# A change to a kernel

A Trainium2 kernel in raw Bass. Each change is traced through the code before it is run; then its result is given, and at the end why.

## The inputs

From the reference program:

~~~python
D_MODEL = 1024
BATCH = 1
SEQ = 1024
DEPTH = 1
MIX_WIDTH = D_MODEL
PLE_DIM = 256
DA_WIDTH = MIX_WIDTH // 2
DA_HEADS = 4
DA_V_DIM = DA_WIDTH // DA_HEADS
DA_HEAD_DIM = DA_V_DIM // 2
ROT_DIM = DA_HEAD_DIM // 4
ROPE_THETA = 500000.0
Q_BLOCK = 128
HG_WIDTH = MIX_WIDTH - DA_WIDTH
HG_HEADS = 4
HG_KEY_DIM = HG_WIDTH // HG_HEADS
HG_VAL_DIM = HG_WIDTH // HG_HEADS
CHUNK = 64
D_FF = 2816
CONV_WIDTH = 3
EPS = 1e-6
IN_SPLIT_SIZES = (
    DA_HEADS * 2 * DA_HEAD_DIM,
    DA_HEADS * 2 * DA_HEAD_DIM,
    DA_HEADS * DA_V_DIM,
    HG_HEADS * HG_KEY_DIM,
    HG_HEADS * HG_KEY_DIM,
    HG_HEADS * HG_KEY_DIM,
    HG_HEADS * HG_VAL_DIM,
    HG_HEADS * HG_VAL_DIM,
)
IN_COLS = sum(IN_SPLIT_SIZES)
IN_SPLIT_POINTS = tuple(int(c) for c in np.cumsum(IN_SPLIT_SIZES)[:-1])
HEAD_DIM = 64
CONV_HEADS = 4
ATTN_HEADS = 8
SGU_HEADS = 4
CONV_W = CONV_HEADS * HEAD_DIM
ATTN_W = ATTN_HEADS * HEAD_DIM
SGU_W = SGU_HEADS * HEAD_DIM
D_MIX = CONV_W + ATTN_W + SGU_W
def setup_inputs(seed=0):
    out = dict(first_inputs(seed))
    for name, value in second_inputs(seed + 1).items():
        if name != "x":
            out[name + "_2"] = value
    return out
def setup_inputs(seed=0):
    import zlib
    import numpy as np
    out = dict(_drawn_inputs(seed))
    spreads = {}
    factors = {'lam_q1': 64.0,
     'hg_lb_gamma': 3.104,
     'ffn_conv_b': 5.149,
     'norm_ple_g': 6.537,
     'q_norm_g_2': 5.144,
     'k_norm_g_2': 7.132,
     'sgu_norm_g_2': 6.376,
     'sgu_b_2': 4.696,
     'norm3_g_2': 36.358}
    for name, (base, spread) in spreads.items():
        noise = np.random.default_rng([zlib.crc32(name.encode()), seed]).standard_normal(out[name].shape)
        drawn = base * np.exp(spread * noise) if base else spread * noise
        out[name] = jnp.asarray(drawn.astype(out[name].dtype))
    for name, factor in factors.items():
        out[name] = (out[name] * factor).astype(out[name].dtype)
    return out
~~~

## The kernel

This version passes the check below. Parts that the changes do not touch are left out, as marked.

~~~python
import itertools
from contextlib import ExitStack
import numpy as np
import concourse.bass as bass
from concourse import mybir
F32 = mybir.dt.float32
F32R = mybir.dt.float32r
I32 = mybir.dt.int32
ALU = mybir.AluOpType
ACT = mybir.ActivationFunctionType
AX_X = mybir.AxisListType.X
P = 128
T = 1024
HALF = 512
KT = 8
# ... lines 16 to 22 left out
HEADS = 4
LEVELS = 7
EPS = 1e-6
# ... lines 26 to 48 left out
U_OUTH = U_OUT + KT
U_PLE = U_OUTH + KT
U_SB = U_PLE + KT
U_CV = U_SB + 3 * HEADS
U_SV = U_CV + 3
U_CV1 = U_SV + 2
U_SU = U_CV1 + 3
U_OUT2 = U_SU + 2
U_PLE2 = U_OUT2 + KT
# ... lines 58 to 62 left out
N_PLE = N_FFN + 1
N_FIN = N_PLE + 1
N_1 = N_FIN + 1
N_QK = N_1 + 1
N_SG = N_QK + HEADS
# ... lines 68 to 75 stand in the diff
H_MIX, H_PLE, H_1, H_3 = range(0, 4 * KT, KT)
E_A22, E_S1, E_S3, E_A11, E_S2, E_A12, E_S4 = range(7)
B_OF = ("T4", "T1", "T3", "B11", "T2", "B21", "B22")
BANK = (0, 1, 2, 3, 4, 3, 4)
BANK_FIRST = (0, 4, 1, 6, 5, 6, 5)
# ... lines 81 to 104 left out
        self.slot = [(order if n < switch else late_order)[n % 4] for n in range(self.entries)]
        self.before = [max([m for m in range(n) if self.slot[m] == self.slot[n]], default=None)
                       for n in range(self.entries)]
# ... lines 108 to 130 left out
    before = 0 if ff is FF1 else FF1.n_pairs + 2 * FF1.groups
# ... lines 132 to 142 left out
def half_no(u, hf):
    return 2 * u + hf + 1
SEGS = [seg for j in range(KT) for seg in
        ([(j, HALF * (j // 4), P * (j % 4 + 1), True)] + ([(j, 0, HALF, False)] if j >= 4 else []))]
NSEG = len(SEGS)
def filling(u0, n, slots, nk=KT, first=0, end=None):
    steps = [(u, hf, k) for u in range(u0, u0 + n) for hf in range(2) for k in range(nk)][first:end]
    return [steps[i * len(steps) // slots:(i + 1) * len(steps) // slots] for i in range(slots)]
def finished(slot, nk=KT):
# ... lines 152 to 154 left out
def da_slots(h):
    if h + 1 < HEADS:
        return filling(*da_fill(h), 3 * KT + 3)
    steps = filling(*da_fill(h), 1)[0]
    return [[steps.pop(0) for _ in range(n)] for n in (1, 1, 0) + (1, 2, 1) * (KT - 1) + (1, 1, 0)]
def da_calm(u):
    h, n = divmod(u - U_DA - 6, 3)
# ... lines 162 to 166 left out
def hg_slots(h):
    steps = filling(*hg_fill(h), 1)[0]
    counts = (5, 6, 3, 3, 2, 3, 2, 4, 2, 1, 2, 1, 2, 3, 2, 2, 2, 3)
    slots = [[steps.pop(0) for _ in range(n)] for n in counts]
    return slots
def out_fill():
    return [[]] * 5 + filling(U_OUT, KT, 2 * LEVELS - 1, HEADS, 0, 51)
def out_bank(j, hf):
    return 6 + hf if j % 2 and j < 6 else hf
# ... lines 176 to 188 stand in the diff
        def at(name, cols, off, dt=F32, parts=P):
            shape = [parts, *cols] if isinstance(cols, tuple) else [parts, cols]
            return nc.alloc_sbuf_tensor_at(name, shape, dt, offset=SBUF_BASE + off)
        def sem(name):
            return ctx.enter_context(nc.semaphore(name))
        KB = 1024
        a_hi = at("a_hi", (KT, T), 0, F32R)
        a_lo = at("a_lo", (KT, T), 32 * KB, F32R)
# ... lines 197 to 200 left out
        w_raw = at("w_raw", (2, T), 160 * KB)
# ... lines 202 to 223 left out
        heads = (cst[:, 24:56], cst[:, 8:40])
# ... lines 225 to 273 left out
        sk = [at("sk_even", (2, T), S0), at("sk_odd", (2, T), 128 * KB)]
        sv = at("sv", T, S0 + 8 * KB)
        svt = at("svt", (KT, P), S0 + 12 * KB)
        sb = at("sb", (4, HALF), S0 + 16 * KB)
        sa = at("sa", (4, HALF), S0 + 24 * KB)
        srem = at("srem", (2, T + 8), S0 + 32 * KB)
# ... lines 280 to 285 stand in the diff
        cp = at("cp", T + 8, S0 + 12 * KB)
        gv = at("gv", (2, T), S0 + 20 * KB)
        gu = at("gu", (2, T), TMP)
        gvt = at("gvt", (2, KT, P), S0 + 48 * KB)
        gw = at("gw", (4, P), S0 + 32 * KB)
        gb = at("gb", (2, P), S0 + 34 * KB)
        gmask = at("gmask", P, S0 + 35 * KB)
        p_raw = [at(f"p_raw{k}", T, S0 + o * KB) for k, o in enumerate((32, 56))]
        e_hi = at("e_hi", (PT, T), S0 + 40 * KB, F32R)
        e_lo_ = [at(f"e_lo_{k}", T, S0 + o * KB, F32R) for k, o in enumerate((32, 56))]
# ... lines 296 to 300 left out
        class Operands:
            def __init__(self, name, places, hidden, squares):
                self.comb = [[at(f"{name}_comb{n}{j}", (4, HALF), pl[n] * KB, F32R) for n in range(2)]
                             for j, pl in enumerate(places)]
# ... lines 305 to 323 left out
        late_sq = [of1.square, of2.square]
        quarter = [w_raw[:, i // 2, i % 2 * HALF:(i % 2 + 1) * HALF] for i in range(4)]
# ... lines 326 to 329 left out
        uv_row = uv[:, :, :].rearrange("p a b -> p (a b)")
        conv = at("conv", T, TMP + 8256 + 4096)
        def ring(tile, r):
            return tile[:, r // 2, r % 2 * HALF:(r % 2 + 1) * HALF]
        ps = ctx.enter_context(nc.psum_tensor("ps", [P, 8, HALF], F32))
# ... lines 335 to 340 stand in the diff
        param_in = sem("param_in")
        w_in = [sem(f"w_in{s}") for s in range(2)]
        w_hi_done = sem("w_hi_done")
        w_split = sem("w_split")
        acc_full = sem("acc_full")
        acc_free = sem("acc_free")
        x_in = [sem(f"x_in{k}") for k in range(KT)]
        x_out = sem("x_out")
# ... lines 349 to 354 left out
        st_sum = sem("st_sum")
        st_var = sem("st_var")
        st_root = sem("st_root")
        st_inv = sem("st_inv")
# ... lines 359 to 364 stand in the diff
        act_step = sem("act_step")
        x_done = sem("x_done")
        xf_ready = sem("xf_ready")
        pos_in = sem("pos_in")
# ... lines 369 to 410 left out
        sq_qk = sem("sq_qk")
        z_mm = sem("z_mm")
        sb_done = sem("sb_done")
        sa_done = sem("sa_done")
# ... lines 415 to 417 left out
        swt_ready = sem("swt_ready")
        so_mm = sem("so_mm")
        so_out = sem("so_out")
# ... lines 421 to 456 left out
        sv_tr = sem("sv_tr")
        sv_ready = sem("sv_ready")
        qk2_ready = sem("qk2_ready")
# ... lines 460 to 468 left out
        def _(sp_):
            sp_.dma_start(vec[:, :], io["vec"]).then_inc(vec_in, 16)
            for k in range(KT):
                sp_.dma_start(x[:, k, :], io["x"][:, k, :]).then_inc(x_in[k], 16)
                if k < 2:
                    sp_.dma_start(w_raw[:, k, :], io["w_mix"][k]).then_inc(w_in[k], 16)
                elif k == 2:
                    sp_.dma_start(posi[:, :], io["pos"]).then_inc(pos_in, 16)
                    sp_.dma_start(cst[:, :], io["cst"]).then_inc(param_in, 16)
                    sp_.dma_start(ident[:, :], io["ident"]).then_inc(param_in, 16)
            sp_.dma_start(swapm[:, :], io["swap"]).then_inc(swap_in, 16)
            def load_mix(u):
                sp_.wait_ge(w_split, u - 1)
                sp_.dma_start(w_raw[:, u % 2, :], io["w_mix"][u]).then_inc(w_in[u % 2], 16)
# ... lines 483 to 511 left out
            def spread_factors(n):
                i = SPREAD.index(n)
                sp_.wait_ge(st_inv, n + 1)
# ... lines 515 to 532 left out
            def weights(name, u0, n, cols=(T, T), first=0, skip=0):
                src = io[name]
                def load(i, s, u):
                    sp_.wait_ge(w_split, u - 1)
                    sp_.dma_start(w_raw[:, s, 0:cols[s]],
                                  src[bass.ds(2 * i + s + skip, 1), :, 0:cols[s]].rearrange("u p n -> (u p) n")
                                  ).then_inc(w_in[s], 16)
                with sp_.Fori(first, n // 2, 1) as i:
                    for s in range(2):
                        load(i, s, u0 + 2 * i + s)
            def load_quarter(ff, name, q, i):
                n = ff.pair0 + q
                if q == 0 and i % 2 and ff.turn == 0:
                    sp_.wait_ge(w_split, U_OUT)
                elif q == 0:
                    sp_.wait_ge(w_split, (U_PLE, U_PLE2)[ff.turn] - 1 + i // 2)
# ... lines 549 to 567 left out
            for k in range(2 * KT):
                u = U_OUT + k
                sp_.wait_ge(w_split, u - 1)
                sp_.dma_start(w_raw[:, u % 2, 0:HALF], io["w_out"][k]).then_inc(w_in[u % 2], 16)
                if k == 0:
                    spread_factors(N_HG + HEADS - 2)
                if k == 1:
                    sp_.wait_ge(acc_full, half_no(U_OUT - 1, 1))
                    for j in range(KT):
                        sp_.dma_start(xpart[j][:, :], io["x"][:, KORD[j], :]).then_inc(x_in[j], 16)
                    load_quarter(FF1, "w_gu", 0, 3)
                    load_quarter(FF1, "w_gu", 0, 1)
            def load_chunk(ff, name, g, c):
# ... lines 581 to 590 left out
                src = io[name][g, :, c * HALF:(c + 1) * HALF]
                if c % 2:
                    sp_.dma_start(quarter[0], src).then_inc(quarter_in[0], 16)
                else:
                    sp_.dma_start(chunk[:, :], src).then_inc(chunk_in, 16)
# ... lines 596 to 605 left out
            def load_p(ff, name, k):
                sp_.wait_ge(f_full, ff.done(ff.n_pairs - 1, E_S1))
                sp_.dma_start(p_raw[k][:, :], io[name][:, k, :]).then_inc(p_in[k], 16)
            def feed_forward_weights(ff, first, second, p_name, emb_name, u0):
# ... lines 610 to 630 left out
                    load_chunk(ff, second, ff.groups - 1, c)
                for h in range(2):
                    load_emb(ff, emb_name, 1, h)
                for u in range(u0, u0 + 2):
                    sp_.wait_ge(e_lo, (ff.emb_entry(1, 1) if u > u0 else ff.down_entry(ff.groups - 1, 3)) + 1)
# ... lines 636 to 642 stand in the diff
            sp_.wait_ge(out_done, 16 * KT)
        @block.gpsimd
        def _(pool):
            pool.memset(der[:, DER["zero"]:DER["zero"] + 1], 0.0).then_inc(der_ready, 1)
            pool.wait_ge(der_ready, 1)
# ... lines 648 to 652 left out
            def split(u0, n, cols=(T, T)):
                def one_unit(u, s, turn, high_there, calm=None):
                    if not high_there:
                        if calm:
                            pool.wait_ge(w_ready, calm[0])
                        pool.wait_ge(w_in[s], 16 * (turn + 1))
                        pool.wait_ge(acc_full, half_no(u - 2, 1))
                        nc.gpsimd.tensor_tensor(w_hi[:, s, 0:cols[s]], w_raw[:, s, 0:cols[s]],
                                                zero.to_broadcast([P, cols[s]]), ALU.add).then_inc(w_hi_done, 1)
# ... lines 662 to 664 left out
                    nc.gpsimd.tensor_tensor(w_lo[:, s, 0:cols[s]], w_raw[:, s, 0:cols[s]],
                                            w_hi[:, s, 0:cols[s]].bitcast(F32), ALU.subtract).then_inc(w_split, 1)
# ... lines 667 to 685 left out
            def lows_and_sums(ff, u0, cols, q):
                for u in range(u0, u0 + KT):
                    s = u % 2
                    pool.wait_ge(w_hi_done, u + 1)
                    nc.gpsimd.tensor_tensor(w_lo[:, s, 0:cols], w_raw[:, s, 0:cols],
                                            w_hi[:, s, 0:cols].bitcast(F32), ALU.subtract).then_inc(w_split, 1)
# ... lines 692 to 700 left out
            def feed_forward(ff, q1, u0):
                tt = nc.gpsimd.tensor_tensor
                def unit_low(u):
                    pool.wait_ge(w_hi_done, u + 1)
                    tt(w_lo[:, u % 2, :], w_raw[:, u % 2, :], w_hi[:, u % 2, :].bitcast(F32),
                       ALU.subtract).then_inc(w_split, 1)
# ... lines 707 to 753 left out
            pool.wait_ge(w_split, U_OUT)
# ... lines 755 to 762 left out
        def _(pe):
            mm = nc.tensor.matmul
            def k_step(u, hf, k, s, hi, lo, nk, bank=None, free=None):
                bank = hf if bank is None else bank
                if k == 0 and hf == 0:
                    pe.wait_ge(w_split, u + 1)
                if k == 0 and free is not None:
                    pe.wait_ge(acc_free, free)
                elif k == 0 and bank == hf and not (isinstance(u, int) and half_no(u, hf) <= 2):
                    pe.wait_ge(acc_free, half_no(u, hf) - 2)
# ... lines 773 to 780 left out
            def gemm_half(u, hf, s, hi, lo, nk, wait_k=None, first=0, end=None):
                for k in range(first, nk if end is None else end):
                    if wait_k:
                        wait_k(k)
                    k_step(u, hf, k, s, hi, lo, nk)
            def fill(slot):
                for u, hf, k in slot:
                    k_step(u, hf, k, u % 2, a_hi, a_lo, KT)
            def fill_out(slot):
                for u, hf, k in slot:
# ... lines 791 to 796 left out
                    k_step(u, hf, k, u % 2, a_hi, a_lo, HEADS, out_bank(j, hf), free)
            def gated_half(u, hf, k):
                if k == 0 and hf == 0:
                    pe.wait_ge(w_split, u + 1)
                if k == 0:
                    pe.wait_ge(acc_free, half_no(u, hf) - (4 if u > U_OUTH else 2))
                bank = 2 * ((u - U_OUTH) % 2) + hf
                cols = slice(hf * HALF, hf * HALF + HALF)
                wh, wl = w_hi[:, u % 2, k * P:(k + 1) * P], w_lo[:, u % 2, k * P:(k + 1) * P]
                mm(ps[:, bank, :], wh, mg_hi[k][:, cols], start=(k == 0), stop=False)
                mm(ps[:, bank, :], wh, mg_lo[k][:, cols], start=False, stop=False)
                last = mm(ps[:, bank, :], wl, mg_hi[k][:, cols], start=False, stop=(k == HEADS - 1))
                if k == HEADS - 1:
                    last.then_inc(acc_full, 1)
            def gemm(u, s, hi, lo, nk, wait_k=None):
                gemm_half(u, 0, s, hi, lo, nk, wait_k)
                gemm_half(u, 1, s, hi, lo, nk)
            def gemm_loop(u0, n, hi, lo, nk, wait_k=None, first=0):
# ... lines 815 to 824 stand in the diff
                pe.wait_ge(st_inv, n + 1)
                for g, bank in enumerate((4, 2)):
                    for r in (0, 2, 1, 3):
                        rows_ = slice(64 * (r // 2), 64 * (r // 2) + 64)
                        for hh in range(2):
                            at_ = 32 * r + 16 * g + 8 * hh
                            last = mm(ps[64 * hh:64 * hh + 64, bank + r // 2, 256 * (r % 2):256 * (r % 2) + 256],
                                      ident[rows_, at_:at_ + 1].to_broadcast([64, 64]), hsm[rows_, :],
                                      start=True, stop=True)
                last.then_inc(st_bc, 1)
            def row_sums(src, first=0, more=False):
                for half, ones in enumerate((lower_rows, upper_rows)):
                    for r in range(4):
                        c = 2 * r + half
                        last = mm(ps[32 * r:32 * r + 32, 7, first:first + P], ones, src[:, c * P:(c + 1) * P],
                                  start=half == 0, stop=half == 1 and not more, skip_group_check=True)
                if more:
                    for r in range(4):
                        last = mm(ps[32 * r:32 * r + 32, 7, first:first + P], guard[:, 32 * r:32 * r + 32],
# ... lines 844 to 849 left out
            def row_bcast(n, bank, src=rsm):
                pe.wait_ge(st_inv, n + 1)
# ... lines 852 to 856 left out
                last.then_inc(st_bc, 1)
            def transposes(src, bank, done):
                for c in range(KT):
                    last = nc.tensor.transpose(ps[:, bank + c // 4, (c % 4) * P:(c % 4 + 1) * P],
                                               src[:, c * P:(c + 1) * P], ident[:, :])
                last.then_inc(done, 1)
# ... lines 863 to 872 left out
            def product(ff, of, q, i):
# ... lines 874 to 883 left out
                bank = (BANK if q else BANK_FIRST)[i]
# ... lines 885 to 887 left out
            def downward(ff, of, g):
                for c in range(4):
                    r = ff.place(ff.down_entry(g, c))
                    pe.wait_ge(e_lo, ff.down_entry(g, c) + 1)
                    for t in range(2):
                        for hf in range(2):
                            n = 2 * KT * (ff.group0 + g) + 4 * c + 2 * t + hf
                            bank = 5 + n % 3
# ... lines 896 to 936 left out
            def feed_forward(ff, of, u_last, n_stat, ss_count):
                t0 = 3 * KPAIR * ff.turn
                for first, end in ((0, 2), (2, 3), (3, 4)):
                    for i in range(4):
                        if first == 0:
                            pe.wait_ge(e_lo, ff.entry(0, i) + 1)
                            if i in (0, 2):
                                pe.wait_ge(acc_free, half_no(u_last - 1, i // 2))
# ... lines 945 to 1036 left out
            for h in range(HEADS):
                slots = da_slots(h)
# ... lines 1039 to 1067 left out
            for h in range(HEADS):
                u = U_HG + 5 * h
                slots = hg_slots(h) if h + 1 < HEADS else out_fill()
# ... lines 1071 to 1123 left out
                if h + 1 == HEADS:
                    pe.wait_ge(acc_free, half_no(U_OUT + 5, 1))
# ... lines 1126 to 1155 left out
            def embedding(n, q0, h0, u0, turn):
                gemm_half(u0, 0, 0, a_hi, a_lo, KT, lambda k: pe.wait_ge(h_lo, h0 + k + 1))
# ... lines 1158 to 1170 left out
                steps = [(0, 0), (0, 1), (1, 0), (1, 1)] + [(hf, k) for k in range(2, KT) for hf in range(2)]
# ... lines 1172 to 1199 left out
            pe.wait_ge(acc_free, half_no(U_SB, 1))
            row_bcast(N_FIN, 2, hsm[:, 0:P])
            def logits(p, n):
                j, k0, w, _ = SEGS[n]
                s = NSEG * p + n
                for hh in range(2):
                    if s >= 2:
                        pe.wait_ge(sa_done, 2 * (s - 2) + hh + 1)
                    r = slice(64 * hh, 64 * hh + 64)
                    mm(ps[:, 2 + 2 * (s % 2) + hh, 0:w], sk[p % 2][r, 0, j * P:(j + 1) * P],
                       sk[p % 2][r, 1, k0:k0 + w], start=True, stop=True).then_inc(z_mm, 1)
            def turn(p, n, hh):
                w = SEGS[n][2]
                s = NSEG * p + n
                pe.wait_ge(sw_ready, 2 * s + hh + 1)
                pe.wait_ge(swt_ready, 2 * s + hh)
# ... lines 1216 to 1219 left out
            def values(p, n):
                j, k0, w, masked = SEGS[n]
                s = NSEG * p + n
                if n == 0 and p or n == 4:
                    pe.wait_ge(so_out, 2 * p + n // 4)
                pe.wait_ge(swt_ready, 2 * s + 2)
                for b in range(w // P):
                    for hh in range(2):
                        r = slice(64 * hh, 64 * hh + 64)
                        last = mm(ps[r, 7, (j % 4) * P:(j % 4 + 1) * P], svt[:, k0 // P + b, r],
# ... lines 1230 to 1258 stand in the diff
                    if n == 1:
# ... lines 1260 to 1269 stand in the diff
            def gate_transposes(j, bank):
                pe.wait_ge(gn_ready, j + 1)
                transposes(gv[:, j, :], bank, g_tr)
            def gate_mix(j):
                pe.wait_ge(gt_ready, 2)
                if j:
                    pe.wait_ge(g_done, 2)
                for hh in range(2):
                    for c in range(KT):
                        last = mm(ps[:, 4 + 2 * hh + c // 4, (c % 4) * P:(c % 4 + 1) * P], gvt[:, j, c, :],
                                  gw[:, 2 * j + hh, :], start=True, stop=True)
                last.then_inc(gs_mm, 1)
            for j in range(2):
                gemm(U_SV + j, (U_SV + j) % 2, a_hi, a_lo, KT)
            proj(U_CV1, 0)
            pe.wait_ge(so_out, 2 * HEADS)
            pe.wait_ge(g_sq, 2)
            head_sums()
# ... lines 1288 to 1322 left out
        def _(dve):
            tt = nc.vector.tensor_tensor
            ts = nc.vector.tensor_scalar
            stt = nc.vector.scalar_tensor_tensor
            steps = [0]
            def step(ins):
                ins.then_inc(dve_step, 1)
                steps[0] += 1
                dve.wait_ge(dve_step, steps[0])
            def col(name, j=0, n=1):
                return vec[:, bass.ds(VEC[name] + j, n)]
            def dcol(name, j=0, n=1):
                return der[:, bass.ds(DER[name] + j, n)]
            def leave(u, dst, first=0, bank=0):
                for hf in range(2):
                    dve.wait_ge(acc_full, half_no(u, hf))
                    tt(dst[:, first + hf * HALF:first + (hf + 1) * HALF], ps[:, bank + hf, :],
                       rstd[:, hf * HALF:(hf + 1) * HALF], ALU.mult).then_inc(acc_free, 1)
            def leave_half(u, hf, dst, bank=None):
                dve.wait_ge(acc_full, half_no(u, hf))
                tt(dst[:, hf * HALF:(hf + 1) * HALF], ps[:, hf if bank is None else bank, :], rstd[:, hf * HALF:(hf + 1) * HALF],
                   ALU.mult).then_inc(acc_free, 1)
            def evict(slot, u0, dsts):
                for u, hf in finished(slot):
                    leave_half(u, hf, dsts[u - u0])
            def prep(q, k, gain, xk, h):
                dve.wait_ge(h_hi, h + k + 1)
                stt(a_lo[:, k, :], xk, gain, a_hi[:, k, :].bitcast(F32), ALU.mult,
                    ALU.subtract).then_inc(h_lo, 1)
                dve.wait_ge(sq_ready, q + k + 1)
# ... lines 1353 to 1363 stand in the diff
                dve.wait_ge(st_root, n + 1)
                nc.vector.reciprocal(rsm[:, :], rsm[:, :]).then_inc(st_inv, 1)
            def da_guard(h):
                if h:
                    dve.wait_ge(st_sum, N_DA + h)
                sums = dsum[:, h % 2, 0, :].rearrange("p (c o) -> p c o", o=1).to_broadcast([P, KT, 16])
                stt(guard[:, :].rearrange("p (c r) -> p c r", c=KT), sums, P * EPS, sums, ALU.mult,
                    ALU.mult).then_inc(guarded, 1)
            def da_inverse(h):
                dve.wait_ge(st_sum, N_DA + h + 1)
                ts(rsm[:, :], ps[:, 7, 0:P], 1.0 / P, None, ALU.mult).then_inc(st_var, 1)
            def da_root(h):
                dve.wait_ge(st_root, N_DA + h + 1)
                nc.vector.reciprocal(rsm[:, :], rsm[:, :]).then_inc(st_inv, 1)
            def table(n, off):
                a, w, dst = ang[:, 0:64], ang2[:, 0:64], turn_[n][:, :]
                step(ts(w, a, float(np.float32(1.0 / TWO_PI)), off, ALU.mult, ALU.add))
                step(ts(w, w, MAGIC, None, ALU.add))
                step(ts(w, w, MAGIC, None, ALU.subtract))
# ... lines 1383 to 1386 left out
                ts(dst, dst, -3.1415925, None, ALU.max).then_inc(ang_ready, 1)
# ... lines 1388 to 1392 left out
            def products():
# ... lines 1394 to 1397 left out
                tt(dcol("lamp", 1), col("lam", 2), col("lam", 3), ALU.mult).then_inc(lam_ready, 1)
                step(tt(dcol("lb", 0, 8), col("gamma0", 0, 8), col("gamma1", 0, 8), ALU.max))
                step(tt(dcol("g0", 0, 8), col("gamma0", 0, 8), dcol("lb", 0, 8), ALU.subtract))
                tt(dcol("g1", 0, 8), col("gamma1", 0, 8), dcol("lb", 0, 8), ALU.subtract).then_inc(g_ready, 1)
# ... lines 1402 to 1435 left out
            def row_max(h, qt, m):
# ... lines 1437 to 1441 left out
                ts(rows[:, m, 1:2], rows[:, m, 0:1], -0.125, None, ALU.mult).then_inc(max_ready, 1)
# ... lines 1443 to 1486 left out
            for h in range(HEADS):
                u_next = da_fill(h)[0]
                slots = da_slots(h)
                if h + 1 < HEADS:
                    next_ = [dq[(h + 1) % 2][:, 0, :], dv[:, :], dq[h % 2][:, 1, :] if h + 2 < HEADS else hq[0][:, :]]
                else:
                    next_ = [hz[0][0][:, :], hz[0][1][:, :]]
# ... lines 1494 to 1550 left out
            for h in range(HEADS):
# ... lines 1552 to 1554 left out
                next_ = [hq[o][:, :], hz[o][0][:, :], hz[o][1][:, :]]
                u_next = hg_fill(h)[0]
                slots = hg_slots(h) if h + 1 < HEADS else out_fill()
# ... lines 1558 to 1562 left out
                def decay_pairs(l):
                    src, first = decays(l)
# ... lines 1565 to 1602 left out
                def decay(l, g):
                    hs, n = 1 << l, HALF >> (l + 1)
                    src, first = decays(l)
                    nb = T >> l
                    at_ = first + g * (nb // 2)
# ... lines 1608 to 1792 left out
            for n in range(KT):
# ... lines 1794 to 1796 left out
                dve.wait_ge(acc_free, half_no(U_OUTH + n, 1))
# ... lines 1798 to 1886 left out
            ts(fin, ps[:, 7, 0:P], 1.0 / T, EPS, ALU.mult, ALU.add).then_inc(st_var, 1)
            dve.wait_ge(st_root, N_FIN + 1)
            nc.vector.reciprocal(fin, fin).then_inc(st_inv, 1)
            dve.wait_ge(st_inv, N_FIN + 1)
            step(stt(both, ps[:, 7, P:2 * P], 1.0 / T, fin, ALU.mult, ALU.mult))
            step(tt(both, both, fin, ALU.mult))
            ts(both, both, EPS, None, ALU.add).then_inc(st_var, 1)
            dve.wait_ge(st_root, N_1 + 1)
            step(nc.vector.reciprocal(both, both))
            tt(both, both, fin, ALU.mult).then_inc(st_inv, 1)
# ... lines 1897 to 1899 left out
            def remains(p, n, hh):
                _, _, w, masked = SEGS[n]
# ... lines 1902 to 1911 left out
            def weights(p, n, hh):
                _, _, w, masked = SEGS[n]
                s = NSEG * p + n
                a = sa[:, 2 * (s % 2) + hh, 0:w]
                dve.wait_ge(sa_done, 2 * s + hh + 1)
                if masked:
                    step(tt(a[:, w - P:w], a[:, w - P:w], ctri[:, :], ALU.mult))
                dve.wait_ge(scanned, 2 * s + hh + 1)
                if s >= 2:
                    dve.wait_ge(sw_tr, 2 * (s - 2) + hh + 1)
                top = T if masked else T - SEGS[n - 1][2]
                tt(sw[:, 2 * (s % 2) + hh, 0:w], a, srem[:, hh, top - w + 1:top + 1],
# ... lines 1924 to 1953 stand in the diff
                step(ts(cc[:, 0, :], cp[:, 0:T], col("conv2_w0", j), None, ALU.mult))
                step(stt(cc[:, 0, :], cp[:, 1:T + 1], col("conv2_w1", j), cc[:, 0, :], ALU.mult, ALU.add))
                step(stt(cc[:, 0, :], cp[:, 2:T + 2], col("conv2_w2", j), cc[:, 0, :], ALU.mult, ALU.add))
                tt(mix[:, j, :], cc[:, 0, :], cc[:, 2, :], ALU.mult).then_inc(mix_ready, 1)
                dve.wait_ge(mix_ready, 2 * HEADS + j + 1)
            def gate_bias(j):
                dve.wait_ge(gs_mm, j + 1)
                for hh in range(2):
                    r = slice(64 * hh, 64 * hh + 64)
                    tt(chunks(mix[r, 6 + j, :], P), banks(4 + 2 * hh)[r, :].rearrange("p (n t) -> p n t", t=P),
                       gb[r, j, :].rearrange("p (o t) -> p o t", o=1).to_broadcast([64, KT, P]),
# ... lines 1965 to 1969 left out
            dve.wait_ge(so_out, 2 * HEADS)
# ... lines 1971 to 1978 left out
            tt(gw[:, :, :], gw[:, :, :], gmask[:, :].rearrange("p (o t) -> p o t", o=1)
               .to_broadcast([P, 4, P]), ALU.mult).then_inc(gw_ready, 1)
            dve.wait_ge(st_bc, bc_no(N_SG))
# ... lines 1982 to 2001 left out
            def squared_tiles(q):
# ... lines 2003 to 2010 left out
                stt(pad[:, 0:T], pad[:, 0:T], 0.0, rstd[:, :], ALU.max, ALU.mult).then_inc(hid_ready, 1)
                some(2 * KT)
                dve.wait_ge(f_full, FF2.done(q, E_A12))
                stt(uv[:, 0, :], ps[:, bk[E_A12], :], 0.0, rstd[:, 0:HALF], ALU.max, ALU.mult).then_inc(f_read, 1)
# ... lines 2015 to 2017 left out
                stt(uv[:, 1, :], uv[:, 1, :], 0.0, rstd[:, HALF:T], ALU.max, ALU.mult).then_inc(hid_ready, 1)
# ... lines 2019 to 2026 left out
        def _(act):
            def av(out, in_, f, **kw):
                return nc.scalar.activation(out, in_, f, **kw)
            steps = [0]
            def step(ins):
                ins.then_inc(act_step, 1)
                steps[0] += 1
                act.wait_ge(act_step, steps[0])
# ... lines 2035 to 2037 left out
            def col(name, j=0, n=1):
                return vec[:, VEC[name] + j:VEC[name] + j + n]
            def dcol(name, j=0, n=1):
                return der[:, DER[name] + j:DER[name] + j + n]
            def prep(q, k, gain, xk):
                av(a_hi[:, k, :], xk, ACT.Copy, scale=gain).then_inc(h_hi, 1)
# ... lines 2044 to 2046 left out
            def head_sqrt(n):
                act.wait_ge(st_var, n + 1)
                av(hsm[:, :], hsm[:, :], ACT.Sqrt).then_inc(st_root, 1)
            def row_sqrt(n, src=rsm[:, :]):
                act.wait_ge(st_var, n + 1)
                av(src, src, ACT.Sqrt).then_inc(st_root, 1)
            def keep_rstd(n, bank=5):
                act.wait_ge(st_bc, bc_no(n))
                av(rstd[:, :], banks(bank), ACT.Copy).then_inc(rstd_ready, 1)
            def gammas():
# ... lines 2057 to 2060 left out
                av(dcol("lame", 0, 2), ps[:, 7, 0:2], ACT.Exp).then_inc(lam_exp, 1)
# ... lines 2062 to 2067 left out
            def first_high(k):
                act.wait_ge(x_in[k], 16)
                av(a_hi[:, k, :], x[:, k, :], ACT.Copy, scale=col("norm_mix", k)).then_inc(h_hi, 1)
# ... lines 2071 to 2251 left out
            def entry_high(ff, e):
                if e >= ff.entry0 + ff.entries:
                    return
                kind, q, i = ff.kinds[e - ff.entry0]
# ... lines 2256 to 2265 left out
                if kind == "emb":
                    act.wait_ge(quarter_in[2 + i], 16 * ff.emb_loads(q))
                    src = quarter[2 + i]
                elif kind == "down" and i % 2:
                    act.wait_ge(quarter_in[0], 16 * first_loads(ff, None, q, i))
                    src = quarter[0]
                elif kind == "down":
                    act.wait_ge(chunk_in, 16 * (2 * (ff.group0 + q) + i // 2 + 1))
                    src = chunk[:, :]
                elif i == E_A11:
                    act.wait_ge(quarter_in[0], 16 * first_loads(ff, q))
                    src = quarter[0]
                elif i == E_A12:
                    act.wait_ge(quarter_in[1], 16 * (n + 1))
                    src = quarter[1]
                elif i == E_A22:
                    act.wait_ge(quarter_in[3], 16 * (n + 2 * ff.turn + 1))
                    src = quarter[3]
                elif i == E_S3:
                    act.wait_ge(s_ready, 4 * n + 2)
                    src = quarter[2]
                else:
                    act.wait_ge(s_ready, 4 * n + {E_S1: 1, E_S2: 3, E_S4: 4}[i])
                    src = asum[:, :]
# ... lines 2290 to 2306 left out
            def squared_high(q, k):
                n = FF1.n_pairs + NB * q + k
                src = uv_row if k else pad[:, 0:T]
# ... lines 2310 to 2335 left out
            def last_down(ff, q, gain, u0):
# ... lines 2337 to 2342 left out
                act.wait_ge(w_in[0], 16 * (u0 // 2 + 1))
                act.wait_ge(f_full, ff.down_done(ff.groups - 1, 2 * KT - 1))
                av(w_hi[:, 0, :], w_raw[:, 0, :], ACT.Copy).then_inc(w_hi_done, 1)
                for n in range(KT + 4, 2 * KT):
                    leave_embedding(ff.turn, n)
                act.wait_ge(w_in[1], 16 * (u0 // 2 + 1))
                act.wait_ge(e_mm, ff.emb_done(1, 1))
                av(w_hi[:, 1, :], w_raw[:, 1, :], ACT.Copy).then_inc(w_hi_done, 1)
# ... lines 2351 to 2354 left out
            for n in range(KT):
# ... lines 2356 to 2362 left out
                act.wait_ge(acc_free, half_no(U_OUTH + n, 1))
# ... lines 2364 to 2386 left out
            def final_high(k):
                if k < KT - 1:
                    act.wait_ge(a_free, k + 1)
                av(a_hi[:, k, :], x[:, k, :], ACT.Copy, scale=dcol("fin_n1", k)).then_inc(h_hi, 1)
            def embedding(u0, turn, n):
                row_sqrt(n)
                keep_rstd(n)
                for k in range(KT):
                    for hf in range(2):
                        c = slice(hf * HALF, (hf + 1) * HALF)
                        act.wait_ge(acc_free, half_no(u0 + k, hf))
# ... lines 2398 to 2404 left out
                    if turn:
                        act.dma_start(io["out"][:, k, :], x[:, k, :]).then_inc(out_done, 16)
                    else:
# ... lines 2408 to 2412 left out
                        av(to[:, 1, :], x[:, k, :], ACT.Square, scale=col("final", k)).then_inc(sq_ready, 1)
                        act.dma_start(x_back[:, k, :], x[:, k, :]).then_inc(x_out, 16)
# ... lines 2415 to 2421 left out
            act.dma_start(past[:, :], io["past"]).then_inc(tri_in, 16)
            act.dma_start(ctri[:, :], io["ctri"]).then_inc(tri_in, 16)
            def betas(p, n, hh, rest):
# ... lines 2425 to 2432 left out
                else:
# ... lines 2434 to 2436 left out
                    av(sa[:, 2 * (s % 2) + hh, 0:w], z, ACT.Sigmoid).then_inc(sa_done, 1)
            def turned_weights(p, n, hh):
                w = SEGS[n][2]
                s = NSEG * p + n
# ... lines 2441 to 2443 left out
                av(swt[:, 2 * (s % 2) + hh, 0:w], ps[:, 6, 0:w], ACT.Copy).then_inc(swt_ready, 1)
            def out_rows(p, n):
                j, _, _, masked = SEGS[n]
                if j % 4 == 3 and (j < 4 or not masked):
                    act.wait_ge(so_mm, 2 * (NSEG * p + n) + 2)
                    c = slice(j // 4 * HALF, (j // 4 + 1) * HALF)
                    av(mix[:, 2 + p, c], ps[:, 7, :], ACT.Copy).then_inc(so_out, 1)
            def square(p, t):
                act.wait_ge(acc_free, half_no(U_SB + 3 * p + t, 1))
                act.wait_ge(st_sum, N_QK + p)
                av((c_buf, ss)[t][:, :], sk[p % 2][:, t, :], ACT.Square).then_inc(sq_qk, 1)
            for p in range(HEADS):
                if p == 0:
                    square(0, 0)
# ... lines 2458 to 2465 stand in the diff
                        betas(p, n, 1, True)
                    if n == 0:
                        act.wait_ge(sv_tr, p + 1)
                        av(svt[:, :, :], banks(6).rearrange("p (c e) -> p c e", c=KT),
                           ACT.Copy).then_inc(sv_ready, 1)
                    if 1 <= n <= NSEG:
                        turned_weights(p, n - 1, 0)
                    if n < NSEG:
                        betas(p, n, 0, False)
                        betas(p, n, 1, False)
                    if 1 <= n <= NSEG:
# ... lines 2477 to 2486 stand in the diff
            act.dma_start(gmask[:, :], io["gmask"]).then_inc(gate_in, 16)
            for j in range(2):
                act.wait_ge(acc_free, half_no(U_SV + j, 1))
                av(gv[:, j, :], gv[:, j, :], ACT.Gelu).then_inc(gelu_done, 1)
# ... lines 2491 to 2493 left out
            head_sqrt(N_SG)
            for j in range(2):
                act.wait_ge(g_tr, j + 1)
                av(gvt[:, j, :, :], banks(6 - 4 * j).rearrange("p (c e) -> p c e", c=KT),
                   ACT.Copy).then_inc(gt_ready, 1)
            for j in range(2):
                act.wait_ge(acc_free, half_no(U_SU + j, 1))
                av(gu[:, j, :], gu[:, j, :], ACT.Gelu).then_inc(gelu_done, 1)
                output_weights_high(U_OUT2 + j, T)
# ... lines 2503 to 2505 left out
                else:
                    act.wait_ge(xf_ready, 1)
                    av(rstd[:, :], rstd_f[:, :], ACT.Copy).then_inc(xf_ready, 1)
# ... lines 2509 to 2522 left out
            act.wait_ge(acc_full, half_no(U_OUT2 + KT - 1, 1))
            entry_high(FF2, FF2.entry0 + 2)
            entry_high(FF2, FF2.entry0 + 3)
            act.wait_ge(acc_free, half_no(U_OUT2 + KT - 1, 1))
# ... lines 2527 to 2571 left out
def kernel(**inputs):
# ... lines 2573 to 2588 left out
    vecs = {
# ... lines 2590 to 2593 left out
        "qn": cols(np.tile(v["q_norm_g_2"][0], 2), 1), "kn": cols(np.tile(v["k_norm_g_2"][0], 2), 1),
# ... lines 2595 to 2624 left out
    arrays["w_mix2"] = tiles(v["w_in_2"][0], order)
# ... lines 2626 to 2633 left out
    io = {k: nc.dram_tensor(f"in_{k}", a.shape, mybir.dt.from_np(a.dtype), kind="ExternalInput").ap()
          for k, a in arrays.items()}
    io["out"] = nc.dram_tensor("out_x", (P, KT, T), F32, kind="ExternalOutput").ap()
# ... lines 2637 to 2640 left out
~~~

## The check

Each version is built for the chip and then run in the instruction-level simulator with its race detector on. The run must end, and the outputs must be finite and agree with the reference within bounds. A version can fail by a data race, a semaphore race, a deadlock, NaN or inf, wrong values, a read of memory that it has not written, or a refusal by the build. The simulator fills memory that was never written with NaN and refuses most reads of bytes that still belong to an earlier tile. The race detector takes semaphore waits and drains, with what follows from them, as order. Queue order serves between TensorE's matmuls and transposes, except in the row-tile case below; on another engine it does not order a compute instruction's write after an earlier compute instruction's read, whatever the distance. It also counts as data races, when nothing orders them, two engines on one PSUM bank and 32-partition quadrant, reads included; two matmuls from different row tiles of one tiling mode into one bank and quadrant; and two Pool instructions in which different Q7 cores both read or both write the same 16 partitions, the cores being counted from each operand's start partition. A wait on an engine's compute instruction covers its earlier compute instructions. Most reads of SBUF or PSUM bytes last written under another tensor's name are refused, padding included.

## Change 1, to the kernel above

~~~diff
--- before.py
+++ after.py
@@ -68,8 +68,9 @@
 N_2 = N_SG + 1
 N_3 = N_2 + 1
 SPREAD = tuple(range(N_DA, N_HG + HEADS - 1))
+SPREAD_QK = tuple(range(N_QK + 1, N_QK + HEADS))
 def bc_no(n):
-    return n + 1 - len([m for m in SPREAD if m <= n])
+    return n + 1 - len([m for m in SPREAD + SPREAD_QK if m <= n])
 F_MIX = 0
 F_MIX2 = F_MIX + KT
 Q_MIX, Q_FFN, Q_PLE, Q_1, Q_2, Q_3 = range(0, 6 * KT, KT)
@@ -176,13 +177,15 @@
 def out_tail():
     return [filling(U_OUT, KT, 1, HEADS, a, b)[0] for a, b in ((51, 55), (55, 60), (60, 64))]
 def sb_fill(p):
-    return (U_SB + 3 * (p + 1), 2) if p + 1 < HEADS else (U_CV, 3)
+    return (U_SB + 3 * (p + 1), 3)
 def sb_slots(p):
     n = 2 * NSEG + 2
     if p + 1 == HEADS:
         return filling(*sb_fill(p), n)
     steps = filling(*sb_fill(p), 1)[0]
-    return [[steps.pop(0) for _ in range(2 if i < 2 or 15 <= i < 19 else 1)] for i in range(n)]
+    counts = [3] * 8 + [2] * 4 + [1] * 4 + [2] * 2 + [1] * 8
+    return [[steps.pop(0) for _ in range(m)] for m in counts]
+S_SUM = 14
 def bass_two_blocks(nc, io):
     ctx = ExitStack()
     with ctx:
@@ -280,6 +283,7 @@
         sw = at("sw", (4, HALF), S0 + 41 * KB)
         swt = at("swt", (4, HALF), S0 + 49 * KB)
         hsm = at("hsm", T // 4, S0 + 57 * KB)
+        spread_qk = at("spread_qk", (2, T), -15 * KB)
         past = at("past", T, TMP)
         ctri = at("ctri", P, TMP + 4 * KB)
         cc = at("cc", (3, T), S0)
@@ -335,6 +339,7 @@
         def banks(a, n=2):
             return ps[:, a:a + n, :].rearrange("p a b -> p (a b)")
         x_back = nc.dram_tensor("x_back", (P, KT, T), F32, kind="Internal").ap()
+        qk_factors = nc.dram_tensor("qk_factors", (HEADS - 1, 4, 4, T // 4), F32, kind="Internal").ap()
         factors = nc.dram_tensor("factors", (len(SPREAD), KT, P), F32, kind="Internal").ap()
         rope = nc.dram_tensor("rope", (3, 8, T), F32, kind="Internal").ap()
         vec_in = sem("vec_in")
@@ -359,6 +364,8 @@
         st_bc = sem("st_bc")
         fac_out = sem("fac_out")
         fac_in = sem("fac_in")
+        qk_fac_out = sem("qk_fac_out")
+        qk_fac_in = sem("qk_fac_in")
         guarded = sem("guarded")
         rstd_ready = sem("rstd_ready")
         dve_step = sem("dve_step")
@@ -636,7 +643,22 @@
                     sp_.dma_start(w_raw[:, u % 2, :], io[emb_name][NE + u - u0]).then_inc(w_in[u % 2], 16)
             feed_forward_weights(FF1, "w_gu", "w_dn", "p", "w_ple", U_PLE)
             weights("w_ple", U_PLE, KT, first=1, skip=NE)
-            weights("w_mix2", U_SB, U_OUT2 - U_SB)
+            def spread_qk_factors(p):
+                sp_.wait_ge(st_inv, N_QK + p + 1)
+                sp_.dma_start(qk_factors[p - 1].rearrange("r g c -> (r g) c"), hsm[0:P:8, :]).then_inc(qk_fac_out, 16)
+                sp_.wait_ge(qk_fac_out, 16 * p)
+                sp_.wait_ge(qk2_ready, 2 * p)
+                for t in range(2):
+                    for hh in range(2):
+                        src = qk_factors[p - 1, :, 2 * t + hh, :].rearrange("(o r) c -> o r c", o=1)
+                        sp_.dma_start(spread_qk[64 * hh:64 * hh + 64, t, :].rearrange("p (r c) -> p r c", r=4),
+                                      src.to_broadcast([64, 4, T // 4])).then_inc(qk_fac_in, 16)
+            for u in range(U_SB, U_OUT2):
+                p, t = divmod(u - U_SB, 3)
+                if t == 2 and 2 <= p <= HEADS:
+                    spread_qk_factors(p - 1)
+                sp_.wait_ge(w_split, u - 1)
+                sp_.dma_start(w_raw[:, u % 2, :], io["w_mix2"][u - U_SB]).then_inc(w_in[u % 2], 16)
             weights("w_out2", U_OUT2, KT)
             feed_forward_weights(FF2, "w_f1", "w_f2", "p2", "w_ple2", U_PLE2)
             weights("w_ple2", U_PLE2, KT, first=1, skip=NE)
@@ -815,10 +837,10 @@
                 with pe.Fori(first, n // 2, 1) as i:
                     for s in range(2):
                         gemm(u0 + 2 * i + s, s, hi, lo, nk, wait_k if s == 0 else None)
-            def head_sums():
+            def head_sums(bank=7):
                 for g, src in enumerate((c_buf, ss)):
                     for r in range(4):
-                        last = mm(ps[32 * r:32 * r + 32, 7, 0:256], heads[g], src[:, 256 * r:256 * r + 256],
+                        last = mm(ps[32 * r:32 * r + 32, bank, 0:256], heads[g], src[:, 256 * r:256 * r + 256],
                                   start=g == 0, stop=g == 1, skip_group_check=True)
                 last.then_inc(st_sum, 1)
             def head_bcast(n):
@@ -1230,29 +1252,25 @@
                                   swt[:, 2 * (s % 2) + hh, b * P:(b + 1) * P], start=(masked and b == 0),
                                   stop=((j < 4 or not masked) and b == w // P - 1), skip_group_check=True)
                 last.then_inc(so_mm, 2)
+            def norm_fill(p, slot):
+                for step in slot:
+                    if step == (U_SB + 3 * (p + 1) + 2, 1, 0):
+                        pe.wait_ge(st_var, N_QK + p + 2)
+                    fill([step])
+            gemm_half(U_SB + 2, 1, U_SB % 2, a_hi, a_lo, KT, end=3)
+            pe.wait_ge(sq_qk, 2)
+            head_sums()
+            gemm_half(U_SB + 2, 1, U_SB % 2, a_hi, a_lo, KT, first=3, end=6)
+            pe.wait_ge(xf_ready, 1)
+            head_bcast(N_QK)
+            gemm_half(U_SB + 2, 1, U_SB % 2, a_hi, a_lo, KT, first=6)
+            pe.wait_ge(qk2_ready, 2)
+            logits(0, 0)
+            logits(0, 1)
             for p in range(HEADS):
                 u = U_SB + 3 * p
-                at_ = 3 if p else 6
-                if p:
-                    gemm_half(u + 2, 0, (u + 2) % 2, a_hi, a_lo, KT)
-                    pe.wait_ge(so_out, 2 * p)
-                    pe.wait_ge(sa_done, 2 * NSEG * p)
-                    pe.wait_ge(swt_ready, 2 * NSEG * p)
-                else:
-                    gemm_half(u + 2, 1, (u + 2) % 2, a_hi, a_lo, KT, end=3)
-                pe.wait_ge(sq_qk, 2 * p + 2)
-                head_sums()
-                gemm_half(u + 2, 1, (u + 2) % 2, a_hi, a_lo, KT, first=at_ - 3, end=at_)
-                if p == 0:
-                    pe.wait_ge(xf_ready, 1)
-                head_bcast(N_QK + p)
-                gemm_half(u + 2, 1, (u + 2) % 2, a_hi, a_lo, KT, first=at_)
-                pe.wait_ge(qk2_ready, 2 * p + 2)
+                more = p + 1 < HEADS
                 slots = sb_slots(p)
-                logits(p, 0)
-                logits(p, 1)
-                pe.wait_ge(acc_free, half_no(u + 2, 1))
-                transposes(sv, 6, sv_tr)
                 for n in range(NSEG + 2):
                     if 2 <= n + 1 < NSEG:
                         logits(p, n + 1)
@@ -1260,10 +1278,31 @@
                         pe.wait_ge(sv_ready, p + 1)
                     if n >= 2:
                         values(p, n - 2)
+                    if n == 0:
+                        if p:
+                            norm_fill(p, slots[0])
+                        pe.wait_ge(acc_free, half_no(u + 2, 1))
+                        pe.wait_ge(swt_ready, 2 * NSEG * p)
+                        pe.wait_ge(so_out, 2 * p)
+                        transposes(sv, 6, sv_tr)
+                        if p == 0:
+                            norm_fill(p, slots[0])
+                        norm_fill(p, slots[1])
+                        continue
                     for hh in range(2):
-                        if 1 <= n <= NSEG:
+                        if n <= NSEG:
                             turn(p, n - 1, hh)
-                        if n <= NSEG:
+                        if n == NSEG and hh and more:
+                            pe.wait_ge(qk2_ready, 2 * p + 4)
+                            logits(p + 1, 0)
+                            logits(p + 1, 1)
+                        if n <= NSEG and more:
+                            norm_fill(p, slots[2 * n + hh])
+                            if 2 * n + hh == S_SUM:
+                                pe.wait_ge(sq_qk, 2 * p + 4)
+                                pe.wait_ge(acc_free, half_no(u + 4, 1))
+                                head_sums(1)
+                        elif n <= NSEG:
                             fill(slots[2 * n + hh])
             def proj(u, hf):
                 gemm_half(u, hf, u % 2, a_hi, a_lo, KT)
@@ -1353,11 +1392,15 @@
                 if q + k:
                     dve.wait_ge(ss_ready, q + k)
                 tt(ss[:, :], ss[:, :], sq[:, k % 2, 0:T], ALU.add).then_inc(ss_ready, 1)
-            def head_inverse(n):
+            def head_mean(n, bank=7):
                 dve.wait_ge(st_sum, n + 1)
-                ts(hsm[:, :], ps[:, 7, 0:256], 1.0 / 64, EPS, ALU.mult, ALU.add).then_inc(st_var, 1)
+                ts(hsm[:, :], ps[:, bank, 0:256], 1.0 / 64, EPS, ALU.mult, ALU.add).then_inc(st_var, 1)
+            def head_factor(n):
                 dve.wait_ge(st_root, n + 1)
                 nc.vector.reciprocal(hsm[:, :], hsm[:, :]).then_inc(st_inv, 1)
+            def head_inverse(n):
+                head_mean(n)
+                head_factor(n)
             def row_inverse(n, scale):
                 dve.wait_ge(st_sum, n + 1)
                 ts(rsm[:, :], ps[:, 7, 0:P], scale, EPS, ALU.mult, ALU.add).then_inc(st_var, 1)
@@ -1924,30 +1967,37 @@
                    ALU.mult).then_inc(sw_ready, 1)
             step(nc.vector.memset(srem[:, :, T:T + 1], 1.0))
             dve.wait_ge(tri_in, 32)
+            leave_half(U_SB + 2, 0, sv[:, :], 4)
+            head_inverse(N_QK)
+            dve.wait_ge(st_bc, bc_no(N_QK))
+            for t, gain in enumerate((dcol("qn"), col("kn"))):
+                stt(sk[0][:, t, :], sk[0][:, t, :], gain, banks(4 - 2 * t), ALU.mult, ALU.mult).then_inc(qk2_ready, 1)
+            leave_half(U_SB + 2, 1, sv[:, :])
+            dve.wait_ge(x_out, 16 * KT)
             for p in range(HEADS):
-                u = U_SB + 3 * p
-                n = N_QK + p
-                leave_half(u + 2, 0, sv[:, :], None if p else 4)
-                head_inverse(n)
-                dve.wait_ge(st_bc, bc_no(n))
-                for t, gain in enumerate((dcol("qn"), col("kn"))):
-                    stt(sk[p % 2][:, t, :], sk[p % 2][:, t, :], gain, banks(4 - 2 * t), ALU.mult,
-                        ALU.mult).then_inc(qk2_ready, 1)
-                leave_half(u + 2, 1, sv[:, :])
                 slots = sb_slots(p)
                 u_next = sb_fill(p)[0]
                 if p + 1 < HEADS:
-                    next_ = [sk[(p + 1) % 2][:, 0, :], sk[(p + 1) % 2][:, 1, :]]
+                    next_ = [sk[(p + 1) % 2][:, 0, :], sk[(p + 1) % 2][:, 1, :], sv[:, :]]
                 else:
                     next_ = [cc[:, j, :] for j in range(3)]
-                dve.wait_ge(x_out, 16 * KT)
                 for n in range(NSEG + 1):
                     if n < NSEG:
                         remains(p, n, 0)
                         remains(p, n, 1)
                         weights(p, n, 0)
                         weights(p, n, 1)
+                    if p + 1 < HEADS:
+                        if 2 * n == S_SUM:
+                            head_mean(N_QK + p + 1, 1)
+                        elif 2 * n == S_SUM + 4:
+                            head_factor(N_QK + p + 1)
                     evict(slots[2 * n] + slots[2 * n + 1], u_next, next_)
+                    if p + 1 < HEADS and 2 * n == S_SUM + 8:
+                        dve.wait_ge(qk_fac_in, 64 * (p + 1))
+                        for t, gain in enumerate((dcol("qn"), col("kn"))):
+                            stt(sk[(p + 1) % 2][:, t, :], sk[(p + 1) % 2][:, t, :], gain, spread_qk[:, t, :],
+                                ALU.mult, ALU.mult).then_inc(qk2_ready, 1)
             def short_conv(j):
                 dve.wait_ge(acc_free, half_no((U_CV1 if j else U_CV) + 2, 1))
                 step(tt(cp[:, 2:T + 2], cc[:, 0, :], cc[:, 1, :], ALU.mult))
@@ -2458,8 +2508,8 @@
                     square(0, 1)
                     act.wait_ge(st_bc, bc_no(N_1))
                     av(rstd_f[:, :], banks(2), ACT.Copy).then_inc(xf_ready, 1)
-                head_sqrt(N_QK + p)
-                act.wait_ge(x_out, 16 * KT)
+                    head_sqrt(N_QK)
+                    act.wait_ge(x_out, 16 * KT)
                 for n in range(NSEG + 2):
                     if n < NSEG:
                         betas(p, n, 0, True)
@@ -2477,10 +2527,11 @@
                         turned_weights(p, n - 1, 1)
                     if n >= 2:
                         out_rows(p, n - 2)
-                    if n == 10 and p + 1 < HEADS:
-                        square(p + 1, 0)
-                if p + 1 < HEADS:
-                    square(p + 1, 1)
+                    if p + 1 < HEADS:
+                        if n in (4, 6):
+                            square(p + 1, n // 2 - 2)
+                        elif n == 8:
+                            head_sqrt(N_QK + p + 1)
             act.wait_ge(so_out, 2 * HEADS)
             act.dma_start(gw[:, :, :], io["gw"]).then_inc(gate_in, 16)
             act.dma_start(gb[:, :, :], io["gb"]).then_inc(gate_in, 16)
~~~

### Trace

1. The diff, hunk by hunk.
- Constants: adds `SPREAD_QK` (N_QK+1..N_QK+3); `bc_no` subtracts them.
- Fill: `sb_fill(p)` gives 3 units; `sb_slots` gets new counts; `S_SUM = 14`.
- Memory: `spread_qk` (2,T) at -15 KB; DRAM `qk_factors` (3,4,4,256).
- Semaphores: `qk_fac_out`, `qk_fac_in`.
- SP: the `w_mix2` loop is unrolled, with `spread_qk_factors` at t == 2, p = 2..4.
- PE: `head_sums(bank)`; head 0's norm stands before the loop, later norms inside the previous head; `logits(p+1, 0/1)` come at n == 12; transposes at n == 0.
- DVE: `head_inverse` is split in two; later heads use `spread_qk`; `sv` leaves through `evict`.
- ACT: squares at n = 4 and 6, root at n = 8.

2. Slot counts. `SEGS` has 4 + 4·2 = 12 entries, so n = 26. The counts have 8+4+4+2+8 = 26 entries and sum to 24+8+4+4+8 = 48 = 3 units · 2 · 8. Call the next head's units A, B, C. A's steps 0-15 end in slot 5, B's 16-31 in slot 11, C half 0 (32-39) in slot 17, C half 1 (40-47) in slots 18-25. PE takes slots 0 and 1 at n = 0 and 2n, 2n+1 up to n = 12, so none is lost. For p = 3, U_SB+12 equals U_CV.

3. Does the sum in bank 1 collide with the fill? `head_sums(1)` follows slot 14, behind `acc_free, half_no(u + 4, 1)`, B's second half, the last tenant of bank 1. Slots 15-17 write bank 0. C half 1 starts in slot 18, where `norm_fill` waits `st_var, N_QK + p + 2`, the increment of the DVE read of bank 1. Each quadrant sees g = 0 with start, then g = 1. The bank is safe. At p = 3 only slots 0 and 1 pass through `norm_fill`, and they hold steps 0-2, so no impossible wait arises.

4. Can the norm chain deadlock? For p = 0:
- ACT n = 4 needs A evicted, at DVE n = 2; ACT n = 6 needs B, at DVE n = 5.
- PE n = 7 needs `sq_qk` 4, from ACT n = 6, whose turned weights and rows need PE n = 6 only.
- `head_mean` at DVE n = 7 needs PE slot 14, itself behind turn(0,6,0), fed by DVE n = 6.
- ACT n = 8 takes the root; DVE n = 9 the reciprocal; DVE n = 11 waits `qk_fac_in` 64; PE n = 12 waits `qk2_ready` 4. Each link points backwards.

5. Does SP arrive in time, and does blocking it starve anyone? `spread_qk_factors(1)` stands before the load of U_SB+8. The load of U_SB+7 waits `w_split` U_SB+6, meaning unit U_SB+5 is split; Pool needs `acc_full` of U_SB+3, finished in slot 5. So SP is there in time, and U_SB+8 is first needed in slot 12 of p = 1. For head 3, SP stops at U_SB+14 after U_SB+11 is split, during p = 2. U_OUT2 is U_SB+22, so that index lies in the loop. No cycle.

6. Data layout of the factors. `head_bcast` picked row 32r+16g+8hh; `hsm[0:P:8]` yields rows 8(4r+2g+hh), stored at [r, 2g+hh]. The reload reads `[p-1, :, 2t+hh, :]` into partitions 64hh.., column 256r+c. `head_sums` put tokens 256r.. in rows 32r, so values match. The broadcast is on a DRAM source, which the Trainium skill's DMA page allows; the destination names each element once.

7. Ordering of the new DMAs. Store to load: SP waits `qk_fac_out, 16 * p`; the skill's DMA page makes the full increment the proof of landing. Four loads total 64, and the wait takes all 64p, never a partial mix. Overwriting `spread_qk` for head p waits `qk2_ready, 2 * p`, after head p-1's reads. The next write of `hsm` follows DVE's `qk_fac_in` wait, which implies the store finished. Head 0's `hsm` readers on PE are covered by `st_bc`.

8. `sk` hazards. Eviction into `sk[(p+1)%2]` waits `acc_full` of matmuls behind logits(p-1,11) on PE. ACT's square reads reach DVE through `sq_qk`, PE and `st_sum` before the in-place `stt`. That `stt` has two SBUF tensors, both from partition 0. `c_buf` and `ss` are rewritten only after `st_sum, N_QK + p + 1`, past head_sums of head p.

9. Removed waits between heads. The old head-start block made DVE wait `st_sum`, ordering weights(p,11)'s reads of `srem` before remains(p+1,0)'s writes. Is that lost? At n = 12 `evict` waits `acc_full` of C half 1, finished in slot 25, which PE issues after turn(p,11,1) waited `sw_ready, 2*s+2`. The order survives. The old `sa_done` wait protected banks 2-5 from the broadcast, now gone for p > 0; logits(p+1,·) carry their own `sa_done` for s-2.

10. Transposes write banks 6 and 7. They wait `swt_ready` 24p and `so_out` 2p, so ACT's reads of both banks are over. `sv` complete: `acc_free, half_no(u + 2, 1)`. Turn(p,0) in bank 6 comes at n = 1 after `sv_ready`. `sv`'s rewrite by C half 0 at DVE n = 8 waits a matmul issued after the transposes. For p = 3, `cc[:, 2]` lies on `sv` and is written as late.

11. Head 0. Its sum in bank 7 is read before `st_inv`, which PE waits for; `logits(0,0)` and `(0,1)` follow `qk2_ready` 2, past DVE's reads of banks 2-5. `bc_no(N_SG)` falls by three, matching the three missing broadcasts.

12. Space at -15 KB: 8 KB, up to -7 KB. The tenants below `SBUF_BASE` are in left-out lines, so an overlap cannot be excluded. The first write comes only after `qk2_ready` 2, and the only reader follows `qk_fac_in`, so its own bytes are always written under this name. The waits inside `betas`, `remains` and `turned_weights` are also unseen.

13. Weighing. Every printed chain closes. The riskiest new access is the reload of `spread_qk`, closed on its own side by `sp_.wait_ge(qk2_ready, 2 * p)` and `dve.wait_ge(qk_fac_in, 64 * (p + 1))`. What remains is the unseen tenant of that memory. The forecast is a pass.

Verdict before the run: it passes the check (chance of passing: 77 in 100).

### Result

The version passed the check. It also gave the right result on a Trainium2 chip.

## Why change 1 passed

A near version failed with a data race:

~~~text
PsumBankConflict: PSUM bank conflict (core 0): Activation READ(ps) and the earlier PE WRITE(ps) both use PSUM bank 7, partitions 0-31, and nothing orders them: the earlier instruction is PE instruction #7810 and engine Activation is only synchronized with PE instructions through #7793.
Prior Instruction I-11947 :  PE Matmult out=[dt.float32@ps_set+3968:[[4096, 128], [1, 128]]] in=[dt.float32@ident_63_set:[[128, 128], [1, 128]], dt.float32@sv_134_set+896:[[1024, 128], [1, 128]]] start_tensor_calc=True stop_tensor_calc=True is_transpose=True tile_size=(128, 128) tile_position=(0, 0)  update:S[sv_tr]++1
[cut]
~~~

From that version to this one:

~~~diff
--- before.py
+++ after.py
@@ -1284,4 +1284,5 @@
                         pe.wait_ge(acc_free, half_no(u + 2, 1))
                         pe.wait_ge(swt_ready, 2 * NSEG * p)
+                        pe.wait_ge(so_out, 2 * p)
                         transposes(sv, 6, sv_tr)
                         if p == 0:
~~~

The easiest place to break is the `transposes(sv, 6, sv_tr)` call, now at n == 0 inside the segment loop. It writes banks 6 and 7 (`bank + c // 4`). The last reader of bank 7 in the previous head is ACT's `out_rows`, `av(mix[:, 2 + p, c], ps[:, 7, :], ACT.Copy).then_inc(so_out, 1)`; bank 6 is read by `turned_weights`, which increments `swt_ready`.

The old head start waited for both, and `pe.wait_ge(so_out, 2 * p)` keeps that. Each head gives two `so_out` increments (segments 3 and 11), so 2p means every earlier copy is done.

`pe.wait_ge(swt_ready, 2 * NSEG * p)` alone does not cover it: in ACT's order `out_rows(p, n - 2)` for segment 11 comes at n = 13, after the last `turned_weights` at n = 12.

The near version lacked only the `so_out` line. Its message names the PE transpose writing bank 7, partitions 0-31 (`sv_tr`), and an Activation read of that bank with nothing ordering them; ACT was synchronized with PE only through #7793, not #7810. The read is likely the `out_rows` copy; the message does not print it. The deciding rule, that two engines on one bank and quadrant must be ordered, reads included, is in the check and in the Trainium skill's PSUM page, where the collision is a real chip error. The near version on a chip: not run.

The trace in hindsight. The forecast was right. Step 10 decided it, naming both waits for banks 6 and 7. Step 5 holds on a recount: three units for each of four heads, then 3 + 2 + 3 + 2, give U_OUT2 = U_SB+22, and before its stop at U_SB+14 SP has issued the load of U_SB+13, whose wait `w_split, u - 1` is for U_SB+12, which means unit U_SB+11 is split. Step 12 rested on left-out lines; the pass settles that no tenant of the bytes at -15 KB clashes, in the simulator, and the chip gave the right result.

To carry over. When a PSUM-writing block moves past a head boundary, list the last reader of every bank it writes and check for a wait that covers each reader's latest read; a wait on an earlier instruction of the same engine does not cover a later read.
